# A change to a kernel

A Trainium2 kernel in Tile. Each change is traced through the code before it is run; then its result is given, and at the end why.

## The inputs

From the reference program:

~~~python
D_MODEL = 1024
BATCH = 1
SEQ = 1024
DEPTH = 1
DEC_BATCH = 1
DEC_SEQ = 32
PAST_LEN = 128
CHUNK = 64
N_PAST_CHUNKS = 8
ATT_HEADS = 8
ATT_HEAD_DIM = 64
ATT_WIDTH = ATT_HEADS * ATT_HEAD_DIM
MAX_REL = 256
REL_SIZE = MAX_REL + CHUNK
M_HEADS = 4
M_HEAD_DIM = 128
M_WIDTH = M_HEADS * M_HEAD_DIM
CONV_W = 4
D_FF = -(-8 * D_MODEL // (3 * 256)) * 256
IN_WIDTH = 3 * ATT_WIDTH + 4 * M_WIDTH + 2 * M_HEADS + 2 * D_MODEL
EPS = 1e-6
NEG = -1e30
kernel_name = 'hybrid_stream_bandattn_mlstm_step'
_drawn_inputs = setup_inputs
def setup_inputs(seed: int = 0) -> dict:
    key = jax.random.key(seed)
    ks = jax.random.split(key, 32)
    f32 = jnp.float32
    D = D_MODEL
    def nrm(k, shape, scale):
        return jax.random.normal(k, shape, f32) * scale
    pc = min(N_PAST_CHUNKS * CHUNK, PAST_LEN)
    b_if = jnp.concatenate([
        nrm(ks[14], (DEPTH, M_HEADS), 0.1),
        jnp.linspace(3.0, 6.0, M_HEADS, dtype=f32)[None, :] + nrm(ks[15], (DEPTH, M_HEADS), 0.1),
    ], axis=-1)
    return {
        'x_prompt': nrm(ks[0], (BATCH, SEQ, D), 1.0),
        'x_sample': nrm(ks[1], (DEC_BATCH, DEC_SEQ, D), 1.0),
        'cache_k': nrm(ks[2], (DEPTH, DEC_BATCH, pc, ATT_HEADS, ATT_HEAD_DIM), 1.0),
        'cache_v': nrm(ks[3], (DEPTH, DEC_BATCH, pc, ATT_HEADS, ATT_HEAD_DIM), 1.0),
        'state_conv': nrm(ks[4], (DEPTH, DEC_BATCH, CONV_W - 1, 2 * M_WIDTH), 1.0),
        'state_C': nrm(ks[5], (DEPTH, DEC_BATCH, M_HEADS, M_HEAD_DIM, M_HEAD_DIM), 1.0),
        'state_n': nrm(ks[6], (DEPTH, DEC_BATCH, M_HEADS, M_HEAD_DIM), 1.0),
        'state_m': nrm(ks[7], (DEPTH, DEC_BATCH, M_HEADS), 1.0),
        'c_prompt': nrm(ks[8], (BATCH, D), 1.0),
        'c_sample': nrm(ks[9], (DEC_BATCH, D), 1.0),
        'w_ada': nrm(ks[10], (DEPTH, D, 6 * D), 0.5 * D ** -0.5),
        'b_ada': nrm(ks[11], (DEPTH, 6 * D), 0.02),
        'g_mix': 1.0 + nrm(ks[12], (DEPTH, D), 0.02),
        'w_in': nrm(ks[13], (DEPTH, D, IN_WIDTH), D ** -0.5),
        'b_if': b_if,
        'conv_w': nrm(ks[16], (DEPTH, CONV_W, 2 * M_WIDTH), CONV_W ** -0.5),
        'conv_b': nrm(ks[17], (DEPTH, 2 * M_WIDTH), 0.02),
        'rel_bias': nrm(ks[18], (DEPTH, ATT_HEADS, REL_SIZE), 0.5),
        'mh_gain': 1.0 + nrm(ks[19], (DEPTH, M_WIDTH), 0.02),
        'w_br_att': nrm(ks[20], (DEPTH, ATT_WIDTH, D), ATT_WIDTH ** -0.5),
        'w_br_mlstm': nrm(ks[21], (DEPTH, M_WIDTH, D), M_WIDTH ** -0.5),
        'w_out': nrm(ks[22], (DEPTH, D, D), D ** -0.5),
        'g_ffn': 1.0 + nrm(ks[23], (DEPTH, D), 0.02),
        'w_gate_up': nrm(ks[24], (DEPTH, D, 2 * D_FF), D ** -0.5),
        'w_down': nrm(ks[25], (DEPTH, D_FF, D), D_FF ** -0.5),
        'g_final': 1.0 + nrm(ks[26], (D,), 0.02),
    }
def setup_inputs(seed=0):
    import zlib
    import numpy as np
    out = dict(_drawn_inputs(seed))
    spreads = {}
    factors = {'cache_k': 3.1, 'rel_bias': 4.908, 'mh_gain': 28.668, 'g_ffn': 8.0, 'g_final': 7.47}
    for name, (base, spread) in spreads.items():
        noise = np.random.default_rng([zlib.crc32(name.encode()), seed]).standard_normal(out[name].shape)
        drawn = base * np.exp(spread * noise) if base else spread * noise
        out[name] = jnp.asarray(drawn.astype(out[name].dtype))
    for name, factor in factors.items():
        out[name] = (out[name] * factor).astype(out[name].dtype)
    return out
~~~

## The kernel

This version passes the check below. Parts that the changes do not touch are left out, as marked.

~~~python
from contextlib import ExitStack
import concourse.bass as bass
import concourse.tile as tile
from concourse import mybir
from concourse.masks import make_identity
from concourse._compat import with_exitstack
F32 = mybir.dt.float32
F32R = mybir.dt.float32r
BF16 = mybir.dt.bfloat16
AF = mybir.ActivationFunctionType
ALU = mybir.AluOpType
ENG = mybir.EngineType
PSUM = bass.MemoryType.PSUM
DRAM = bass.MemoryType.DRAM
P = 128
D = 1024
S = 1024
TS = 32
T = S + TS
NT = 352
TILES = [(0, NT), (NT, 2 * NT), (2 * NT, 3 * NT)]
KD = D // P
H = 8
DH = 64
MH = 4
DFF = 2816
NF = DFF // P
EPS = 1e-6
BIG = 1e30
WIN = 640
FLEN = 767
NB = 9
NC = NB * MH
QA, KA, VA, QM, KM, VM, OM, GT, GA, GM = 0, 512, 1024, 1536, 2048, 2560, 3072, 3584, 3592, 4616
R_ADA, R_GMIX, R_GFFN, R_GAIN, R_CW, R_CB, R_C = 0, 48, 56, 64, 68, 100, 108
PASSES = ((0, 0), (1, 0), (0, 1))
def col_segments(lo, hi):
    out = []
    if lo < S:
        out.append((0, lo, min(hi, S)))
    if hi > S:
        out.append((1, max(lo, S), hi))
    return out
class Weights:
    def __init__(self):
        self.blocks = []
        self.loaded = self.split_n = self.done = 0
    def add(self, block):
        self.blocks.append(block)
    def advance(self):
        blocks = self.blocks
        n = len(blocks)
        while self.done < n and blocks[self.done][2] == 0:
            self.done += 1
        while True:
            if self.split_n < min(n, self.done + 2) and self.split_n < self.loaded:
                x = blocks[self.split_n]
                x[3] = x[1](x[3])
                self.split_n += 1
            elif self.loaded < min(n, self.split_n + 3):
                x = blocks[self.loaded]
                x[3] = x[0]()
                self.loaded += 1
            else:
                return
    def use(self, w):
        self.advance()
        assert any(w is x for x in self.blocks[self.done:self.split_n])
        return w[3]
    def used(self, w):
        w[2] -= 1
class Side:
    def __init__(self):
        self.jobs = []
        self.later = []
    def start(self, gen, steps, ticks):
        job = [gen, steps / ticks, 0.0]
        self.jobs.append(job)
        return job
    def step(self, job):
        try:
            next(job[0])
            return True
        except StopIteration:
            self.jobs.remove(job)
            return False
    def tick(self):
        for job in list(self.jobs):
            job[2] += job[1]
            while job[2] >= 1.0 and job in self.jobs:
                job[2] -= 1.0
                self.step(job)
    def drain(self, job):
        while job in self.jobs:
            self.step(job)
    def flush(self):
        todo, self.later = self.later, []
        for fn in todo:
            fn()
# ... lines 100 to 109 left out
):
# ... lines 111 to 116 left out
    cp = ctx.enter_context(tc.tile_pool(name="const", bufs=1))
    slots = ctx.enter_context(tc.tile_pool(name="slots", bufs=16))
    wraw = ctx.enter_context(tc.tile_pool(name="wraw", bufs=3))
    wsp = ctx.enter_context(tc.tile_pool(name="wsp", bufs=2))
    tmp = ctx.enter_context(tc.tile_pool(name="tmp", bufs=4))
    dr = ctx.enter_context(tc.tile_pool(name="scratch", bufs=1, space=DRAM))
    mm = ctx.enter_context(tc.tile_pool(name="mm", bufs=3, space=PSUM))
    ps = ctx.enter_context(tc.tile_pool(name="ps", bufs=1, space=PSUM))
# ... lines 125 to 127 left out
    def nm(s):
        uid[0] += 1
        return f"{s}_{uid[0]}"
    def slot(shape, dt=F32):
        return slots.tile(shape, dt, tag="s", name=nm("s"))
    def tmpt(shape=(P, T), dt=F32):
        return tmp.tile(list(shape), dt, tag="t", name=nm("t"))
    def mmt():
        return mm.tile([P, 512], F32, tag="mm", name=nm("mm"))
    def ps_s():
        return ps.tile([P, 1024], F32, tag="S", name=nm("psS"))
    def ps_t():
        return ps.tile([P, 1024], F32, tag="PT", name=nm("psT"))
    def ps_v():
        return ps.tile([P, 512], F32, tag="pv", name=nm("psV"))
    def f(ap):
        return ap.bitcast(F32)
    side = Side()
    W = Weights()
    ident = cp.tile([P, P], F32, name="ident")
    make_identity(nc, ident)
    ones = cp.tile([P, 2], F32, name="ones")
    pool.memset(ones, 1.0)
    mhalf = cp.tile([P, 16], F32, name="mhalf")
# ... lines 152 to 169 left out
    NR = R_C + 16
    cols = cp.tile([P, NR], F32, name="cols")
    csil = cp.tile([P, 2, KD], F32, name="csil")
    csr = cp.tile([P, KD, 4], F32R, name="csr")
    def param_cols():
        pt = ps_v()
        pe.transpose(pt[:, :NR], prow[:NR], ident[:NR, :NR])
        dve.tensor_copy(cols, pt[:, :NR])
        act.activation(csil, cols[:, R_C:R_C + 16].rearrange("p (c k) -> p c k", c=2), AF.Silu)
        csk = csil.rearrange("p c k -> p k c")
        dve.tensor_copy(csr[:, :, 0:2], csk)
        dve.tensor_tensor(csr[:, :, 2:4], csk, f(csr[:, :, 0:2]), op=ALU.subtract)
    def bc2(ap):
        return ap.unsqueeze(1).to_broadcast([P, 2, KD])
    def bcast_cols(dst, col, widths, base):
        at, i = base, 0
        while i < len(widths):
            pt = mmt()
            o, start = 0, at
            while i < len(widths) and o + widths[i] <= 512:
                n = widths[i]
                pe.matmul(pt[:, o:o + n], col[:n, i:i + 1].to_broadcast([n, P]), ident[:n, :n],
# ... lines 192 to 196 left out
    ssq = cp.tile([P, NB], F32, name="ssq")
    pool.memset(ssq, 1.0)
    rstd = cp.tile([P, NB], F32, name="rstd")
    xres = dr.tile([KD, P, T], F32, name="xres")
# ... lines 201 to 205 left out
    def square_sum(i):
        n = P if i < 8 else TS
        src = xtok[i] if i < 8 else xsm
        junk = tmpt((P, D), BF16)
        dve.tensor_tensor_reduce(junk[:n], src, src, 1.0, 0.0, ALU.mult, ALU.add, ssq[:n, i:i + 1])
    def x_transposes(g, j):
        pt = mmt()
        for i in range(4):
            pe.transpose(pt[:, i * P:(i + 1) * P], xtok[g * 4 + i][:, j * P:(j + 1) * P], ident)
        act.activation(xTs[j][:, g * 512:(g + 1) * 512], pt, AF.Copy)
# ... lines 216 to 227 left out
    pool.tensor_scalar(ssq, ssq, 1.0 / D, EPS, op0=ALU.mult, op1=ALU.add)
    pool.tensor_tensor(rstd, ssq, mhalf[:, :NB], op=ALU.pow)
    param_cols()
    RB = tmpt()
# ... lines 232 to 247 left out
    for b in range(2):
        act.activation(arow[:, b * 1024:(b + 1) * 1024], psA[b][:4], AF.Copy)
    pt = ps_v()
    for b in range(16):
        pe.transpose(pt[:, 4 * b:4 * b + 4], arow[:, b * P:(b + 1) * P], ident[:4, :4])
    acol = cp.tile([P, 64], F32, name="acol")
    dve.tensor_copy(acol, pt[:, :64])
    ac3 = acol.rearrange("p (b c) -> p c b", c=4)
    amod = cp.tile([P, 2, 16], F32, name="amod")
    dve.tensor_tensor(amod, ac3[:, 0:2], ac3[:, 2:4], op=ALU.add)
    sh1 = cp.tile([P, 2, KD], F32, name="sh1")
    s1 = cp.tile([P, 2, KD], F32, name="s1")
# ... lines 260 to 264 left out
    def first_h(j):
        h = slot([P, 2, T], F32R)
        hp = tmpt()
        for c, a, b in col_segments(0, T):
            act.activation(h[:, 0, a:b], xTs[j][:, a:b], AF.Identity, bias=sh1[:, c, j:j + 1],
                           scale=s1[:, c, j:j + 1])
            pool.tensor_scalar(hp[:, a:b], xTs[j][:, a:b], s1[:, c, j:j + 1], sh1[:, c, j:j + 1],
                               op0=ALU.mult, op1=ALU.add)
        dve.tensor_tensor(h[:, 1], hp, f(h[:, 0]), op=ALU.subtract)
        hs.append(h)
    def weight(parts, nk, uses=3, cuts=1):
        def load():
            raw = wraw.tile([P, KD, P], F32, tag="wraw", name=nm("wraw"))
            k = 0
            for src in parts:
                n = src.shape[0] // P
                sp.dma_start(raw[:, k:k + n], src.rearrange("(k p) c -> p k c", p=P))
                k += n
            return raw
        def split(raw):
            wt = wsp.tile([P, 2, KD, P], F32R, tag="wsp", name=nm("wsp"))
            for c in range(cuts):
                ks = slice(c * nk // cuts, (c + 1) * nk // cuts)
                act.activation(wt[:, 0, ks], raw[:, ks], AF.Copy)
                eng = pool if cuts > 1 else dve
                eng.tensor_tensor(wt[:, 1, ks], raw[:, ks], f(wt[:, 0, ks]), op=ALU.subtract)
            return wt
        return [load, split, uses, None]
    def unit(w, w0, xt, lo, hi, last=True):
        wt = W.use(w)
        pt = mmt()
        n = len(xt)
        for k in range(n):
            for q, (a, b) in enumerate(PASSES):
                pe.matmul(pt[:, :hi - lo], wt[:, a, w0 + k], xt[k][:, b, lo:hi],
                          start=(k == 0 and q == 0), stop=(k == n - 1 and q == 2))
            if k == n // 2:
                side.flush()
            if k % 2 == 1:
                side.tick()
        if last:
            W.used(w)
        return pt[:, :hi - lo]
    def split_to(dst, src, lo, hi):
        act.activation(dst[:, 0, lo:hi], src, AF.Copy)
        dve.tensor_tensor(dst[:, 1, lo:hi], src, f(dst[:, 0, lo:hi]), op=ALU.subtract)
    gp_cm = tc.tile_pool(name="gates", bufs=1)
    gp = gp_cm.__enter__()
    att_cm = tc.tile_pool(name="att", bufs=2)
    ap_ = att_cm.__enter__()
    ya_d = dr.tile([4, P, T], F32, name="ya_d")
    rb_d = dr.tile([H, P, FLEN], F32, name="rb_d")
    g_d = dr.tile([16, P, T], F32, name="g_d")
    m_d = dr.tile([NC, P], F32, name="m_d")
    def w_cols(c0):
        return weight([w_in[:, c0:c0 + P]], KD)
    plan = []
    att_q, att_k, att_v, vst_t, kf_t, vf_t = {}, {}, {}, {}, {}, {}
    def k_block(hp):
        w = w_cols(KA + hp * P)
        def run():
            kt = att_k[hp] = slot([P, 2, T], F32R)
            kf = ap_.tile([P, T - 512], F32, tag="kf", name=nm("kf"), bufs=1)
            for lo, hi in TILES:
                pt = unit(w, 0, hs, lo, hi)
                split_to(kt, pt, lo, hi)
                a = max(lo, 512)
                if a < hi:
                    act.activation(kf[:, a - 512:hi - 512], pt[:, a - lo:], AF.Copy)
            W.advance()
            side.later.append(lambda: k_tail(hp, kf))
        run.w = w
        return run
    def k_tail(hp, kf):
        pt = mmt()
        for i in range(4):
            pe.transpose(pt[:, i * P:(i + 1) * P], kf[:, i * P:(i + 1) * P], ident)
        put_tokens(pt, new_k_p, hp)
        pt = mmt()
        pe.transpose(pt[:TS, :P], kf[:, 512:], ident)
        stg = ap_.tile([P, 4, P], F32, tag="stg", name=nm("stg"), bufs=2)
        dve.tensor_copy(stg[:TS, 0], pt[:TS, :P])
        sp.dma_start(new_k_s[0, 0].rearrange("t h d -> t (h d)")[:, hp * P:(hp + 1) * P], stg[:TS, 0])
    def put_tokens(pt, out, hp):
        stg = ap_.tile([P, 4, P], F32, tag="stg", name=nm("stg"), bufs=2)
        act.activation(stg, pt.rearrange("p (i c) -> p i c", i=4), AF.Copy)
        sp.dma_start(out[0, 0].rearrange("(i p) h d -> p i (h d)", p=P)[:, :, hp * P:(hp + 1) * P], stg)
    def v_block(hp):
        w = w_cols(VA + hp * P)
        def run():
            vf = tmpt()
            for lo, hi in TILES:
                pt = unit(w, 0, hs, lo, hi)
                act.activation(vf[:, lo:hi], pt, AF.Copy)
            W.advance()
            side.later.append(lambda: v_tail(hp, vf))
        run.w = w
        return run
    def v_tail(hp, vf):
        vt = att_v[hp] = slot([P, 2, KD, P], F32R)
        vst = vst_t[hp] = ap_.tile([TS, 2, P], F32R, tag="vst", name=nm("vst"))
# ... lines 366 to 374 left out
        pt = mmt()
        pe.transpose(pt[:TS, :P], vf[:, S:T], ident)
        stg = ap_.tile([P, 4, P], F32, tag="stg", name=nm("stg"), bufs=2)
# ... lines 378 to 381 left out
    def q_block(hp):
        w = w_cols(QA + hp * P)
        def run():
            qt = att_q[hp] = slot([P, 2, T], F32R)
            for lo, hi in TILES:
                pt = unit(w, 0, hs, lo, hi)
                act.activation(qt[:, 0, lo:hi], pt, AF.Copy, scale=DH ** -0.5)
                dve.scalar_tensor_tensor(qt[:, 1, lo:hi], pt, DH ** -0.5, f(qt[:, 0, lo:hi]),
                                         op0=ALU.mult, op1=ALU.subtract)
        run.w = w
        return run
    def gate_block(g, j):
        w = w_cols((GA, GM)[g] + j * P)
        def run():
            raw = tmpt()
            for lo, hi in TILES:
                pt = unit(w, 0, hs, lo, hi)
                act.activation(raw[:, lo:hi], pt, AF.Copy)
            sp.dma_start(g_d[2 * j + g], raw)
        run.w = w
        return run
    ckv_t = []
    def cache_kv():
# ... lines 405 to 410 left out
        pt = mmt()
# ... lines 412 to 419 left out
    def rel_bias_tile(h):
        bt = ap_.tile([P, WIN], F32, tag="bias", name=nm("bias"))
        base = rb_d[h]
        sp.dma_start(bt, bass.AP(base.tensor, base.offset + 127, [[FLEN - 1, P], [1, WIN]]))
        pool.memset(bt[0:64, 576:640], -BIG)
        pool.memset(bt[64:128, 0:64], -BIG)
        return bt
    def attention(hp):
# ... lines 428 to 432 left out
        def scores(it):
# ... lines 434 to 439 left out
            st = ap_.tile([P, WIN], F32, tag="st", name=nm("st"), bufs=3)
            mx = ap_.tile([P, 4], F32, tag="mx", name=nm("mx"), bufs=4)
            if qi < 8:
                n, q0 = P, qi * P
                k0 = max(0, q0 - 512)
                w = q0 + P - k0
                parts = [(0, 0, w)] if w <= 512 else [(0, 0, w // 2), (512, w // 2, w)]
                for o, a, b in parts:
                    for q, (x, y) in enumerate(PASSES):
                        pe.matmul(sc[:, o:o + b - a], qt[hd, x, q0:q0 + P], kt[hd, y, k0 + a:k0 + b],
                                  start=(q == 0), stop=(q == 2))
                so, bi, sv = st[:, :w], bt[:, WIN - w:], sc[:, :w]
                if len(parts) == 2:
                    so = so.rearrange("p (a b) -> p a b", a=2)
                    bi = bi.rearrange("p (a b) -> p a b", a=2)
                    sv = sc.rearrange("p (a b) -> p a b", a=2)[:, :, :w // 2]
            else:
                n, w = TS, P + TS
                for q, (x, y) in enumerate(PASSES):
# ... lines 459 to 466 left out
        def normalise(st, mx, n, w):
            dve.reciprocal(mx[:n, 3:4], mx[:n, 2:3])
            pool.tensor_scalar(st[:n, :w], st[:n, :w], mx[:n, 3:4], 1.0, op0=ALU.mult, op1=ALU.mult)
        def transposed(st, n, w):
            pT = ps_t()
            pv = ap_.tile([P, 2, WIN], F32R, tag="pT", name=nm("pT"))
            if n == P:
                for b in range(w // P):
                    pe.transpose(pT[:, b * P:(b + 1) * P], st[:, b * P:(b + 1) * P], ident)
                cuts = [(P, 0, w)]
            else:
                pe.transpose(pT[:, :TS], st[:TS, :P], ident[:TS, :TS])
                pe.transpose(pT[:TS, TS:2 * TS], st[:TS, P:w], ident[:TS, :TS])
# ... lines 480 to 483 left out
        def low_part(pT, pv, cuts):
            for m, a, b in cuts:
                dve.tensor_tensor(pv[:m, 1, a:b], pT[:m, a:b], f(pv[:m, 0, a:b]), op=ALU.subtract)
        def values(it, pv, w):
            hh, qi = it
            hd = slice(hh * DH, (hh + 1) * DH)
            if qi % 4 == 0:
                yps[0] = ps_v()
            yp = yps[0]
            if qi < 8:
# ... lines 494 to 500 left out
                if qi % 4 == 3:
                    act.activation(yaT[hd, q0 - 384:q0 + P], yp[:DH], AF.Copy)
            else:
                c0 = (2 * hp + hh) * DH
                for q, (x, y) in enumerate(PASSES):
# ... lines 506 to 509 left out
        items = [(hh, qi) for hh in range(2) for qi in range(9)]
        n = len(items)
        sts, pvs = {}, {}
        for i in range(n + 3):
            if 0 <= i - 2 < n:
                st, mx, m, w = sts.pop(i - 2)
                pT, pv, cuts = transposed(st, m, w)
                pvs[i - 2] = (pv, w)
# ... lines 518 to 523 left out
            if 0 <= i - 3:
                values(items[i - 3], *pvs.pop(i - 3))
            yield
        sp.dma_start(ya_d[hp], yaT)
        if "ya" in dbg:
            sp.dma_start(dbg["ya"][hp], yaT)
    ATT_STEPS = 21
    GT9 = gp.tile([P, NB, 8], F32, name="gates9")
    bif = gp.tile([P, 8], F32, name="bif")
    scol = gp.tile([P, 24], F32, name="scol")
    vms = gp.tile([TS, 2, 2, P + 1], F32, name="vms")
    gw = gp.tile([P, 6, NC], F32, name="gw")
    gt = gp.tile([NC, 7, P], F32, name="gt")
    mrow = gp.tile([1, 4, NC], F32, name="mrow")
    mcol = gp.tile([NC, 2], F32, name="mcol")
    wc = gp.tile([P, 4, NC], F32, name="wc")
    ncv = gp.tile([P, 6, KD], F32, name="ncv")
    tri = gp.tile([P, P], F32, name="tri")
    maskbig = gp.tile([P, P], F32, name="maskbig")
# ... lines 543 to 556 left out
        pt = mmt()
# ... lines 558 to 560 left out
    def vm_block(pr):
        wd = 256 + (8 if pr == 0 else 0)
        def load():
            raw = slot([P, KD, 264])
            sp.dma_start(raw[:, :, :256],
                         w_in[:, VM + pr * 256:VM + (pr + 1) * 256].rearrange("(k p) c -> p k c", p=P))
            if pr == 0:
                sp.dma_start(raw[:, :, 256:264], w_in[:, GT:GT + 8].rearrange("(k p) c -> p k c", p=P))
            return raw
        def split(raw):
            wh, wl = slot([P, KD, 264], F32R), slot([P, KD, 264], F32R)
            act.activation(wh[:, :, :wd], raw[:, :, :wd], AF.Copy)
            dve.tensor_tensor(wl[:, :, :wd], raw[:, :, :wd], f(wh[:, :, :wd]), op=ALU.subtract)
            return wh, wl
        w = [load, split, NB, None]
        def run():
            vp = vm[pr] = slot([P, 8, 2, P + 1])
            pool.memset(vp[:, :, :, P:P + 1], 1.0)
            for i in range(NB):
                whl = W.use(w)
                n = P if i < 8 else TS
                pt = mmt()
                for k in range(KD):
                    for q, (a, b) in enumerate(PASSES):
                        pe.matmul(pt[:n, :wd], hs[k][:, a, i * P:i * P + n], whl[b][:, k, :wd],
                                  start=(k == 0 and q == 0), stop=(k == KD - 1 and q == 2))
                    if k == KD // 2:
                        side.flush()
                    if k % 2 == 1:
                        side.tick()
                W.used(w)
                dst = vp[:, i, :, :P] if i < 8 else vms[:, pr, :, :P]
                act.activation(dst, pt[:n, :256].rearrange("p (h c) -> p h c", h=2), AF.Copy)
                if pr == 0:
                    dve.tensor_tensor(GT9[:n, i], pt[:n, 256:264], bif[:n], op=ALU.add)
            W.advance()
            if pr == 0:
                gate_jobs.append(side.start(gate_math(), 1, 1))
        run.w = w
        return run
    gate_jobs = []
    def gcol(i):
        return gw[:, i].rearrange("p (b h) -> p b h", b=NB)
    def gate_math():
        fx = GT9[:, :, 4:8]
# ... lines 606 to 615 left out
        dve.tensor_tensor(z2, z, z, op=ALU.mult)
        yield
        dve.tensor_scalar(acc, z2, 1.0 / 17.0, 1.0 / 15.0, op0=ALU.mult, op1=ALU.add)
        for c in (13, 11, 9, 7, 5, 3, 1):
            dve.tensor_tensor(acc, acc, z2, op=ALU.mult)
            dve.tensor_scalar(acc, acc, 1.0 / c, None, op0=ALU.add)
            yield
        dve.tensor_tensor(acc, acc, z, op=ALU.mult)
        yield
        dve.tensor_scalar(acc, acc, 2.0, None, op0=ALU.mult)
        dve.scalar_tensor_tensor(lf, fx, 0.0, acc, op0=ALU.min, op1=ALU.subtract)
        yield
        dve.memset(gw[32:64, 0, 32:36], 0.0)
        dve.memset(gw[64:128, 0, 32:36], 0.0)
        pt = mmt()
        pe.matmul(pt[:, :NC], tri, gw[:, 0], start=True, stop=True)
        dve.tensor_copy(gw[:, 4], pt[:, :NC])
        yield
        dve.tensor_tensor(cs, GT9[:, :, 0:4], bcs, op=ALU.subtract)
        yield
        dve.memset(gw[32:64, 5, 32:36], -BIG)
        dve.memset(gw[64:128, 5, 32:36], -BIG)
        pt = mmt()
        pe.transpose(pt[:NC, 0:P], gw[:, 5], ident)
        pe.transpose(pt[:NC, P:2 * P], gw[:, 4], ident)
        dve.tensor_copy(gt[:, 0:2], pt[:NC, :2 * P].rearrange("p (a t) -> p a t", a=2))
        yield
        cT, bT, PM, M, WI, EN, WS = (gt[:, i] for i in range(7))
        dve.tensor_tensor_scan(PM, cT, cT, -3.0e38, op0=ALU.max, op1=ALU.max)
        yield
        pt = mmt()
        pe.transpose(pt[:1, 0:NC], PM[:, P - 1:P], ident[:NC, :NC])
        pe.transpose(pt[:1, 64:64 + NC], bT[:, P - 1:P], ident[:NC, :NC])
        dve.tensor_copy(mrow[:, 0], pt[:1, 0:NC])
        yield
        dve.tensor_copy(mrow[:, 1], pt[:1, 64:64 + NC])
        yield
        dve.memset(mrow[:, 3, 0:4], 0.0)
        sp.dma_start(mrow[:, 3, 32:36], state_m[0])
        for h in range(MH):
            dve.tensor_tensor_scan(mrow[:, 2, h:32:4], mrow[:, 0, h:32:4], mrow[:, 1, h:32:4], 0.0,
                                   op0=ALU.max, op1=ALU.add)
        dve.tensor_copy(mrow[:, 3, 4:32], mrow[:, 2, 0:28])
        yield
        dve.tensor_tensor(mrow[:, 2, 32:36], mrow[:, 0, 32:36], mrow[:, 3, 32:36], op=ALU.max)
        yield
        dve.tensor_tensor(mrow[:, 2, 32:36], mrow[:, 2, 32:36], mrow[:, 1, 32:36], op=ALU.add)
        yield
        sp.dma_start(new_m_p[0], mrow[:, 2, 28:32])
        sp.dma_start(new_m_s[0], mrow[:, 2, 32:36])
        pt = mmt()
        pe.matmul(pt[:NC, 0:1], mrow[:, 3], ones[:1, 0:1], start=True, stop=True)
        dve.tensor_copy(mcol[:, 0:1], pt[:NC, 0:1])
        yield
        dve.tensor_scalar(M, PM, mcol[:, 0:1], None, op0=ALU.max)
        sp.dma_start(m_d, M)
        dve.tensor_scalar(mcol[:, 1:2], M[:, P - 1:P], -1.0, None, op0=ALU.mult)
        act.activation(WI, M, AF.Exp, bias=mcol[:, 0:1], scale=-1.0)
        yield
        dve.tensor_tensor(EN, M, bT, op=ALU.add)
        yield
        act.activation(EN, EN, AF.Exp, scale=-1.0)
        yield
        act.activation(WS, cT, AF.Exp, bias=mcol[:, 1:2])
        yield
        dve.tensor_scalar(WS, WS, P ** -0.5, None, op0=ALU.mult)
        pt = mmt()
        for i, r in enumerate((WI, EN, WS)):
            pe.transpose(pt[:, i * NC:(i + 1) * NC], r, ident[:NC, :NC])
        pe.matmul(pt[:, 3 * NC:4 * NC], WI[:, P - 1:P].to_broadcast([NC, P]), ident[:NC, :NC],
                  start=True, stop=True)
        dve.tensor_copy(wc, pt[:, :4 * NC].rearrange("p (a c) -> p a c", a=4))
        yield
    def conv_block(b):
        w = w_cols(QM + b * P)
        def run():
            h = b % MH
            if qk[h] is None:
                qk[h] = slot([P, 2, T])
            xin = tmpt((P, 3 + S + 3 + TS))
            pool.memset(xin[:, 0:3], 0.0)
            pool.tensor_copy(xin[:, S + 3:S + 6], scol[:, b::8])
            for lo, hi in TILES:
                pt = unit(w, 0, hs, lo, hi)
                for c, x, y in col_segments(lo, hi):
                    act.activation(xin[:, x + 3 + 3 * c:y + 3 + 3 * c], pt[:, x - lo:y - lo], AF.Copy)
            W.advance()
            conv_jobs.append(side.start(conv_tail(b, xin, qk[h][:, b // 4]), 5, 10))
        run.w = w
        return run
    conv_jobs = []
    def conv_tail(b, xin, dst):
        cuts = ((dst[:, 0:S], 0, S), (dst[:, S:T], S + 3, TS))
# ... lines 709 to 712 left out
        pool.tensor_copy(ncv[:, 3:6, b], xin[:, S + 3 + TS:])
        yield
        for j in range(1, 4):
            for o, x0, n in cuts:
                dve.scalar_tensor_tensor(o, xin[:, x0 + j:x0 + j + n],
                                         cols[:, R_CW + 8 * j + b:R_CW + 8 * j + b + 1], o,
                                         op0=ALU.mult, op1=ALU.add)
            yield
        act.activation(dst, dst, AF.Silu)
        yield
    mp_t = []
    def mlstm(pr):
        mp = mp_t[0]
        h0 = 2 * pr
        C = mp.tile([P, 2, P + 1], F32, tag="C", name=nm("C"), bufs=3)
        pool.memset(C, 0.0)
        st = {"C": C}
        hT = slot([P, 2, T])
        hm_n[pr] = hT
        def state_out(C, oc, on):
            for hh in range(2):
                sp.dma_start(oc[0, 0, h0 + hh], C[:, hh, :P])
                sp.dma_start(on[0, 0, h0 + hh:h0 + hh + 1].rearrange("o d -> d o"), C[:, hh, P:P + 1])
        def first(i):
            n = P if i < 8 else TS
            t0 = i * P
            mb = mp.tile([P, 2, P], F32, tag="mb", name=nm("mb"), bufs=3)
            r0 = i * 4 + h0
            src = m_d[r0:r0 + 2]
            sp.dma_start(mb, bass.AP(src.tensor, src.offset, [[0, P], [P, 2], [1, P]]))
            pa = ps_s()
            for hh in range(2):
                pe.matmul(pa[:n, hh * P:hh * P + n], qk[h0 + hh][:, 1, t0:t0 + n], qk[h0 + hh][:, 0, t0:t0 + n],
                          start=True, stop=True)
                pe.transpose(pa[:n, 512 + hh * P:512 + (hh + 1) * P], qk[h0 + hh][:, 1, t0:t0 + n], ident)
            Wt = mp.tile([P, 2, P], F32, tag="W", name=nm("W"), bufs=3)
            for hh in range(2):
                r = r0 + hh
                dve.scalar_tensor_tensor(Wt[:n, hh, :n], mb[:n, hh, :n], gw[:n, 5, r:r + 1], maskbig[:n, :n],
                                         op0=ALU.subtract, op1=ALU.max)
            act.activation(Wt[:n, :, :n], Wt[:n, :, :n], AF.Exp, scale=-1.0)
            kw = mp.tile([P, 2, P], F32, tag="kw", name=nm("kw"))
            for hh in range(2):
                r = r0 + hh
                act.activation(kw[:n, hh], pa[:n, 512 + hh * P:512 + (hh + 1) * P], AF.Copy,
                               scale=wc[:n, 2, r:r + 1])
            return pa, Wt, kw, n, t0
        def weigh(pa, Wt, n):
            sv = pa[:n, :256].rearrange("p (h t) -> p h t", h=2)[:, :, :n]
            dve.scalar_tensor_tensor(Wt[:n, :, :n], sv, P ** -0.5, Wt[:n, :, :n], op0=ALU.mult, op1=ALU.mult)
        def second(i, Wt, kw, n, t0):
            if i == 8:
                state_out(st["C"], new_C_p, new_n_p)
                C = st["C"] = mp.tile([P, 2, P + 1], F32, tag="C", name=nm("C"), bufs=3)
                for hh in range(2):
                    sp.dma_start(C[:, hh, :P], state_C[0, 0, h0 + hh])
                    sp.dma_start(C[:, hh, P:P + 1], state_n[0, 0, h0 + hh:h0 + hh + 1].rearrange("o d -> d o"))
            C = st["C"]
            v = vm[pr][:, i] if i < 8 else vms[:, pr]
            r0 = i * 4 + h0
            pn, pc = ps_t(), ps_v()
            for hh in range(2):
                pe.matmul(pn[:n, 512 + hh * 129:512 + (hh + 1) * 129], qk[h0 + hh][:, 0, t0:t0 + n], C[:, hh],
                          start=True, stop=True)
            for hh in range(2):
                pe.matmul(pc[:, hh * 129:(hh + 1) * 129], kw[:n, hh], v[:n, hh], start=True, stop=True)
            for hh in range(2):
                pe.matmul(pn[:n, hh * 129:(hh + 1) * 129], Wt[:n, hh, :n], v[:n, hh], start=True, stop=True)
            num = mp.tile([P, 2, P + 1], F32, tag="num", name=nm("num"), bufs=3)
            for hh in range(2):
                r = r0 + hh
                act.activation(num[:n, hh], pn[:n, 512 + hh * 129:512 + (hh + 1) * 129], AF.Copy,
                               scale=wc[:n, 0, r:r + 1])
            Cn = mp.tile([P, 2, P + 1], F32, tag="C", name=nm("C"), bufs=3)
            for hh in range(2):
                r = r0 + hh
                dve.scalar_tensor_tensor(Cn[:, hh], C[:, hh], wc[:, 3, r:r + 1], pc[:, hh * 129:(hh + 1) * 129],
                                         op0=ALU.mult, op1=ALU.add)
            st["C"] = Cn
            dve.tensor_tensor(num[:n], num[:n], pn[:n, :258].rearrange("p (h c) -> p h c", h=2), op=ALU.add)
            dn = mp.tile([P, 4, 2], F32, tag="dn", name=nm("dn"), bufs=3)
            den = num[:n, :, P]
            dve.scalar_tensor_tensor(dn[:n, 0], den, -1.0, den, op0=ALU.mult, op1=ALU.max)
            dve.tensor_tensor(dn[:n, 0], dn[:n, 0], wc[:n, 1, r0:r0 + 2], op=ALU.max)
            dve.reciprocal(dn[:n, 1], dn[:n, 0])
            sq = mp.tile([P, P], F32, tag="sq", name=nm("sq"))
            for hh in range(2):
                act.activation(sq[:n], num[:n, hh, :P], AF.Square, scale=dn[:n, 1, hh:hh + 1],
                               accum_out=dn[:n, 2, hh:hh + 1])
            pool.tensor_scalar(dn[:n, 2], dn[:n, 2], 1.0 / P, EPS, op0=ALU.mult, op1=ALU.add)
            pool.tensor_tensor(dn[:n, 3], dn[:n, 2], mhalf[:n, 0:2], op=ALU.pow)
            return num, dn
        def third(num, dn, n, t0):
            pt = ps_v()
            for hh in range(2):
                dve.tensor_scalar(num[:n, hh, :P], num[:n, hh, :P], dn[:n, 1, hh:hh + 1], dn[:n, 3, hh:hh + 1],
                                  op0=ALU.mult, op1=ALU.mult)
                pe.transpose(pt[:, hh * P:hh * P + n], num[:n, hh, :P], ident[:n, :n])
            for hh in range(2):
                act.activation(hT[:, hh, t0:t0 + n], pt[:, hh * P:hh * P + n], AF.Copy,
                               scale=cols[:, R_GAIN + h0 + hh:R_GAIN + h0 + hh + 1])
        a, b = {}, {}
        for i in range(NB + 2):
            if i < NB:
                a[i] = first(i)
            if 0 <= i - 2:
                num, dn, n, t0 = b.pop(i - 2)
                third(num, dn, n, t0)
            yield
            if i < NB:
                weigh(a[i][0], a[i][1], a[i][3])
            if 0 <= i - 1 < NB:
                _, Wt, kw, n, t0 = a.pop(i - 1)
                b[i - 1] = second(i - 1, Wt, kw, n, t0) + (n, t0)
            yield
        state_out(st["C"], new_C_s, new_n_s)
    ML_STEPS = 2 * (NB + 2)
    amod2 = cp.tile([P, 4, 2, KD], F32, name="amod2")
    gt1, sh2, s2, gt2 = (amod2[:, i] for i in range(4))
    def ada_rest():
        for ch in range(8):
            ac = tmpt((P, 2, 512))
            for k in range(KD):
                wa = gp.tile([P, 512], F32, tag="wa", name=nm("wa"), bufs=2)
                sp.dma_start(wa, w_ada[k * P:(k + 1) * P, 2 * D + ch * 512:2 * D + (ch + 1) * 512])
                for c in range(2):
                    if k == 0:
                        dve.tensor_scalar(ac[:, c], wa, csil[:, c, 0:1], None, op0=ALU.mult)
                    else:
                        dve.scalar_tensor_tensor(ac[:, c], wa, csil[:, c, k:k + 1], ac[:, c],
                                                 op0=ALU.mult, op1=ALU.add)
                yield
            pt = mmt()
            for c in range(2):
                for j in range(4):
                    o = c * 4 + j
                    pe.matmul(pt[:, o:o + 1], ac[:, c, j * P:(j + 1) * P], ones[:, 0:1], start=True, stop=True)
            r0 = R_ADA + 2 * KD + ch * 4
            dve.tensor_tensor(amod2[:, ch // 2, :, (ch % 2) * 4:(ch % 2 + 1) * 4],
                              pt[:, :8].rearrange("p (c k) -> p c k", c=2),
                              cols[:, r0:r0 + 4].unsqueeze(1).to_broadcast([P, 2, 4]), op=ALU.add)
            yield
        dve.tensor_scalar(s2, s2, 1.0, None, op0=ALU.add)
        dve.tensor_tensor(s2, s2, bc2(cols[:, R_GFFN:R_GFFN + KD]), op=ALU.mult)
    ADA_STEPS = 72
    om = [None, None]
    ym, ya = [], []
    def om_block(b):
        w = w_cols(OM + b * P)
        def run():
            if b % 2 == 0:
                om[b // 2] = slot([P, 2, T])
            for lo, hi in TILES:
                pt = unit(w, 0, hs, lo, hi)
                act.activation(om[b // 2][:, b % 2, lo:hi], pt, AF.Copy)
        run.w = w
        return run
    def branch_operands():
        for b in range(4):
            o = om[b // 2][:, b % 2]
            act.activation(o, o, AF.Sigmoid)
            dve.tensor_tensor(o, o, hm_n[b // 2][:, b % 2], op=ALU.mult)
            y = slot([P, 2, T], F32R)
            yield
            split_to(y, o, 0, T)
            ym.append(y)
            yield
        if "ym" in dbg:
            for h in range(MH):
                sp.dma_start(dbg["ym"][h], om[h // 2][:, h % 2])
        for b in range(4):
            raw = tmpt()
            sp.dma_start(raw, ya_d[b])
            y = slot([P, 2, T], F32R)
            split_to(y, raw, 0, T)
            ya.append(y)
            yield
    BR_STEPS = 12
    def chain(*gens):
        for g in gens:
            yield from g
    def b_qkv(hp):
        return [k_block(hp), v_block(hp), q_block(hp)]
    gates = [(g, j) for j in range(KD) for g in range(2)]
    def b_gates(a, b):
        return [gate_block(g, j) for g, j in gates[a:b]]
    def mix(a, b):
        out = []
        for i, x in enumerate(a):
            out.append(x)
            out += b[i * len(b) // len(a):(i + 1) * len(b) // len(a)]
        return out
    def open_mls():
        att_cm.__exit__(None, None, None)
        mls_cm = tc.tile_pool(name="mls", bufs=2)
        mp_t.append(mls_cm.__enter__())
        mp_t.append(mls_cm)
    def after_mls():
        pt = mmt()
        pe.transpose(pt[:48, :P], ncv, ident)
        ncr = tmpt((48, P))
        dve.tensor_copy(ncr, pt[:48, :P])
        sp.dma_start(new_conv_p[0, 0].rearrange("j (r c) -> (j r) c", c=P), ncr[0:24])
        sp.dma_start(new_conv_s[0, 0].rearrange("j (r c) -> (j r) c", c=P), ncr[24:48])
    nothing = lambda: None
    segs = [
        (nothing, b_qkv(0), None, 0),
        (nothing, mix(b_qkv(1), b_gates(0, 2)), lambda: attention(0), ATT_STEPS),
        (nothing, mix(b_qkv(2), b_gates(2, 4)), lambda: attention(1), ATT_STEPS),
        (nothing, mix(b_qkv(3), b_gates(4, 6)), lambda: attention(2), ATT_STEPS),
        (mlstm_setup, [vm_block(0), conv_block(0), conv_block(4), conv_block(1), conv_block(5)],
         lambda: attention(3), ATT_STEPS),
        (open_mls, [vm_block(1), conv_block(2), conv_block(6), conv_block(3), conv_block(7)],
         lambda: mlstm(0), ML_STEPS),
        (after_mls, [om_block(b) for b in range(4)] + b_gates(6, 16),
         lambda: chain(mlstm(1), branch_operands()), ML_STEPS + BR_STEPS + 2),
    ]
    for _, blocks, _, _ in segs:
        for run in blocks:
            W.add(run.w)
    w_merge = [weight([w_bra[:, j * P:(j + 1) * P], w_brm[:, j * P:(j + 1) * P]], KD) for j in range(KD)]
    parts = [TILES[:2], TILES[2:]]
    w_o = [[weight([w_out[:, j * P:(j + 1) * P]], KD, len(p), 3 - len(p)) for j in range(KD)] for p in parts]
    groups = [range(0, 6), range(6, 12), range(12, 17), range(17, 22)]
    w_f, w_d = {}, {}
    for gi, grp in enumerate(groups):
        for fb in grp:
            w_f[fb] = (weight([w_gu[:, fb * P:(fb + 1) * P]], KD),
                       weight([w_gu[:, DFF + fb * P:DFF + (fb + 1) * P]], KD))
        for pi, p in enumerate(parts if gi == len(groups) - 1 else [TILES]):
            for j in range(KD):
                w_d[gi, pi, j] = weight([w_down[grp[0] * P:(grp[-1] + 1) * P, j * P:(j + 1) * P]], len(grp), len(p))
    for w in w_merge + w_o[0] + w_o[1]:
        W.add(w)
    for gi, grp in enumerate(groups):
        for fb in grp:
            W.add(w_f[fb][0])
            W.add(w_f[fb][1])
        for pi in range(2 if gi == len(groups) - 1 else 1):
            for j in range(KD):
                W.add(w_d[gi, pi, j])
    W.advance()
    cache_kv()
    for j in range(KD):
        first_h(j)
    if "h" in dbg:
        for j in range(KD):
            for c in range(2):
                sp.dma_start(dbg["h"][j, :, c], f(hs[j][:, c]))
    for i, (before, blocks, gen, steps) in enumerate(segs):
        before()
        job = None
        if i == 1:
            ada = side.start(ada_rest(), ADA_STEPS, 330)
        if gen is not None:
            job = side.start(gen(), steps, 12 * len(blocks) - 4)
        for run in blocks:
            run()
        for c in conv_jobs + gate_jobs:
            side.drain(c)
        if job:
            side.drain(job)
    side.drain(ada)
    side.flush()
    mp_t[1].__exit__(None, None, None)
    gp_cm.__exit__(None, None, None)
    x2p = ctx.enter_context(tc.tile_pool(name="x2p", bufs=1))
    x2 = [x2p.tile([P, T], F32, name=f"x2_{j}") for j in range(KD)]
    merged = []
    for j in range(KD):
        ga, gm = tmpt(), tmpt()
        sp.dma_start(ga, g_d[2 * j])
        sp.dma_start(gm, g_d[2 * j + 1])
        sp.dma_start(x2[j], xres[j])
# ... lines 987 to 999 left out
    def modulate(j, lo, hi):
        hp = x2p.tile([P, NT], F32, tag="sl", name=nm("hp"), bufs=4)
        for c, a, b in col_segments(lo, hi):
            hv = hp[:, a - lo:b - lo]
            dve.scalar_tensor_tensor(hv, x2[j][:, a:b], s2[:, c, j:j + 1], rb2[:, a:b], op0=ALU.mult, op1=ALU.mult)
            act.activation(h2[j][:, 0, a:b], hv, AF.Identity, bias=sh2[:, c, j:j + 1])
            dve.scalar_tensor_tensor(h2[j][:, 1, a:b], hv, sh2[:, c, j:j + 1], f(h2[j][:, 0, a:b]),
                                     op0=ALU.add, op1=ALU.subtract)
    def second_norm(tiles):
        a0, a1 = tiles[0][0], tiles[-1][1]
        subs = [(a, min(a + P, a1)) for a in range(a0, a1, P)]
        pt = ps_v()
        rs = x2p.tile([P, 2, 8], F32, tag="rs", name=nm("rs"), bufs=2)
        dve.memset(rs[:, 0], 1.0)
# ... lines 1014 to 1020 left out
        for j in range(KD):
            if len(h2) <= j:
                h2.append(slot([P, 2, T], F32R))
            for lo, hi in tiles:
                modulate(j, lo, hi)
                yield
    for pi, tiles in enumerate(parts):
        if pi == 1:
            job = side.start(second_norm(parts[0]), 18, 24)
        for j in range(KD):
            for lo, hi in tiles:
# ... lines 1032 to 1037 left out
                else:
                    sq = x2p.tile([P, NT], F32, tag="sl", name=nm("sq2"), bufs=4)
                    act.activation(sq, x2[j][:, lo:hi], AF.Square)
                    pool.tensor_tensor(ss[:, lo:hi], ss[:, lo:hi], sq, op=ALU.add)
        if pi == 1:
            side.drain(job)
    if "x2" in dbg:
        for j in range(KD):
# ... lines 1046 to 1048 left out
    def finish(a, b):
        n = b - a
        py = ps_s() if (a // P) % 2 == 0 else ps_t()
        for j in range(KD):
            pe.transpose(py[:n, j * P:(j + 1) * P], x2[j][:, a:b], ident)
        st = x2p.tile([P, 2], F32, tag="fst", name=nm("fst"), bufs=2)
        y = tmpt((P, D))
        act.activation(y[:n], py[:n], AF.Square, accum_out=st[:n, 0:1])
        pool.tensor_scalar(st[:n, 0:1], st[:n, 0:1], 1.0 / D, EPS, op0=ALU.mult, op1=ALU.add)
        pool.tensor_tensor(st[:n, 1:2], st[:n, 0:1], mhalf[:n, 0:1], op=ALU.pow)
        dve.scalar_tensor_tensor(y[:n], py[:n], st[:n, 1:2], gB[:n], op0=ALU.mult, op1=ALU.mult)
        sp.dma_start(y_prompt[0, a:b] if a < S else y_sample[0], y[:n])
    def finish_some(ranges):
        for a, b in ranges:
            finish(a, b)
            yield
    def gate_unit(fb, t):
        lo, hi = t
        pg = unit(w_f[fb][0], 0, h2, lo, hi)
        sl = x2p.tile([P, NT], F32, tag="sl", name=nm("sl"), bufs=4)
        act.activation(sl, pg, AF.Silu)
        return sl
    def up_unit(fb, t, sl, at):
        lo, hi = t
        pu = unit(w_f[fb][1], 0, h2, lo, hi)
        dve.tensor_tensor(sl, pu, sl, op=ALU.mult)
        split_to(at, sl, lo, hi)
    for gi, grp in enumerate(groups):
        acts = []
        for fb in grp:
            at = slot([P, 2, T], F32R)
            if fb == 0:
                job = side.start(second_norm(parts[1]), 10, 14)
                sl = [gate_unit(fb, t) for t in TILES[:2]]
                for t, x in zip(TILES[:2], sl):
                    up_unit(fb, t, x, at)
                side.drain(job)
                up_unit(fb, TILES[2], gate_unit(fb, TILES[2]), at)
            else:
                sl = [gate_unit(fb, t) for t in TILES]
                for t, x in zip(TILES, sl):
                    up_unit(fb, t, x, at)
            acts.append(at)
        last = gi == len(groups) - 1
        for pi, part in enumerate(parts if last else [TILES]):
            if pi == 1:
                job = side.start(finish_some([(i * P, (i + 1) * P) for i in range(5)]), 5, 20)
            for j in range(KD):
                for lo, hi in part:
# ... lines 1098 to 1101 left out
            if pi == 1:
                side.drain(job)
    for _ in finish_some([(i * P, (i + 1) * P) for i in range(5, 8)] + [(S, T)]):
        pass
_INS = ["x_prompt", "x_sample", "cache_k", "cache_v", "state_conv", "state_C", "state_n", "state_m",
        "c_prompt", "c_sample", "w_ada", "b_ada", "g_mix", "w_in", "b_if", "conv_w", "conv_b", "rel_bias",
        "mh_gain", "w_br_att", "w_br_mlstm", "w_out", "g_ffn", "w_gate_up", "w_down", "g_final"]
_KV = (1, 1, 512, H, DH)
_OUTS = [(1, S, D), (1, TS, D), _KV, _KV, (1, 1, 3, D), (1, 1, MH, P, P), (1, 1, MH, P), (1, 1, MH),
         (1, 1, TS, H, DH), (1, 1, TS, H, DH), (1, 1, 3, D), (1, 1, MH, P, P), (1, 1, MH, P), (1, 1, MH)]
def kernel(**inputs):
# ... lines 1113 to 1119 left out
    for name in _INS:
# ... lines 1121 to 1125 left out
        args.append(nc.dram_tensor(f"in_{name}_dram", a.shape, _mybir.dt.from_np(a.dtype), kind="ExternalInput").ap())
    for i, shape in enumerate(_OUTS):
        args.append(nc.dram_tensor(f"out_{i}_dram", shape, F32, kind="ExternalOutput").ap())
    with _tile.TileContext(nc) as tc:
        hybrid_stream_step(tc, *args)
    r = _run(nc, [arrays], core_ids=[0])
    return tuple(r.results[0][f"out_{i}_dram"] for i in range(len(_OUTS)))
~~~

## The check

Each version is built for the chip and then run in the instruction-level simulator with its race detector on. The run must end, and the outputs must be finite and agree with the reference within bounds. A version can fail by a data race, a semaphore race, a deadlock, NaN or inf, wrong values, a read of memory that it has not written, or a refusal by the build. The simulator fills memory that was never written with NaN and refuses most reads of bytes that still belong to an earlier tile. Tile gives a tile its slot at its first write; tiles of one tag take their slots in the order in which the code first writes them, while other ready work may be reordered; a deadlock over slots is found when the kernel is built.

## Change 1, to the kernel above

~~~diff
--- before.py
+++ after.py
@@ -73,8 +73,8 @@
     def __init__(self):
         self.jobs = []
         self.later = []
-    def start(self, gen, steps, ticks):
-        job = [gen, steps / ticks, 0.0]
+    def start(self, gen, steps, ticks, delay=0):
+        job = [gen, steps / ticks, -delay * steps / ticks]
         self.jobs.append(job)
         return job
     def step(self, job):
@@ -627,6 +627,7 @@
         yield
         dve.memset(gw[32:64, 0, 32:36], 0.0)
         dve.memset(gw[64:128, 0, 32:36], 0.0)
+        yield
         pt = mmt()
         pe.matmul(pt[:, :NC], tri, gw[:, 0], start=True, stop=True)
         dve.tensor_copy(gw[:, 4], pt[:, :NC])
@@ -635,6 +636,7 @@
         yield
         dve.memset(gw[32:64, 5, 32:36], -BIG)
         dve.memset(gw[64:128, 5, 32:36], -BIG)
+        yield
         pt = mmt()
         pe.transpose(pt[:NC, 0:P], gw[:, 5], ident)
         pe.transpose(pt[:NC, P:2 * P], gw[:, 4], ident)
@@ -642,6 +644,7 @@
         yield
         cT, bT, PM, M, WI, EN, WS = (gt[:, i] for i in range(7))
         dve.tensor_tensor_scan(PM, cT, cT, -3.0e38, op0=ALU.max, op1=ALU.max)
+        yield
         yield
         pt = mmt()
         pe.transpose(pt[:1, 0:NC], PM[:, P - 1:P], ident[:NC, :NC])
@@ -663,6 +666,7 @@
         yield
         sp.dma_start(new_m_p[0], mrow[:, 2, 28:32])
         sp.dma_start(new_m_s[0], mrow[:, 2, 32:36])
+        yield
         pt = mmt()
         pe.matmul(pt[:NC, 0:1], mrow[:, 3], ones[:1, 0:1], start=True, stop=True)
         dve.tensor_copy(mcol[:, 0:1], pt[:NC, 0:1])
@@ -679,6 +683,7 @@
         act.activation(WS, cT, AF.Exp, bias=mcol[:, 1:2])
         yield
         dve.tensor_scalar(WS, WS, P ** -0.5, None, op0=ALU.mult)
+        yield
         pt = mmt()
         for i, r in enumerate((WI, EN, WS)):
             pe.transpose(pt[:, i * NC:(i + 1) * NC], r, ident[:NC, :NC])
@@ -724,6 +729,8 @@
     def mlstm(pr):
         mp = mp_t[0]
         h0 = 2 * pr
+        for job in conv_jobs + gate_jobs:
+            side.drain(job)
         C = mp.tile([P, 2, P + 1], F32, tag="C", name=nm("C"), bufs=3)
         pool.memset(C, 0.0)
         st = {"C": C}
@@ -778,7 +785,7 @@
                 pe.matmul(pc[:, hh * 129:(hh + 1) * 129], kw[:n, hh], v[:n, hh], start=True, stop=True)
             for hh in range(2):
                 pe.matmul(pn[:n, hh * 129:(hh + 1) * 129], Wt[:n, hh, :n], v[:n, hh], start=True, stop=True)
-            num = mp.tile([P, 2, P + 1], F32, tag="num", name=nm("num"), bufs=3)
+            num = mp.tile([P, 2, P + 1], F32, tag="num", name=nm("num"), bufs=4)
             for hh in range(2):
                 r = r0 + hh
                 act.activation(num[:n, hh], pn[:n, 512 + hh * 129:512 + (hh + 1) * 129], AF.Copy,
@@ -802,23 +809,28 @@
             pool.tensor_scalar(dn[:n, 2], dn[:n, 2], 1.0 / P, EPS, op0=ALU.mult, op1=ALU.add)
             pool.tensor_tensor(dn[:n, 3], dn[:n, 2], mhalf[:n, 0:2], op=ALU.pow)
             return num, dn
-        def third(num, dn, n, t0):
-            pt = ps_v()
+        def scaled(num, dn, n):
             for hh in range(2):
                 dve.tensor_scalar(num[:n, hh, :P], num[:n, hh, :P], dn[:n, 1, hh:hh + 1], dn[:n, 3, hh:hh + 1],
                                   op0=ALU.mult, op1=ALU.mult)
+        def third(num, n, t0):
+            pt = ps_v()
+            for hh in range(2):
                 pe.transpose(pt[:, hh * P:hh * P + n], num[:n, hh, :P], ident[:n, :n])
             for hh in range(2):
                 act.activation(hT[:, hh, t0:t0 + n], pt[:, hh * P:hh * P + n], AF.Copy,
                                scale=cols[:, R_GAIN + h0 + hh:R_GAIN + h0 + hh + 1])
-        a, b = {}, {}
-        for i in range(NB + 2):
+        a, b, c = {}, {}, {}
+        for i in range(NB + 3):
             if i < NB:
                 a[i] = first(i)
-            if 0 <= i - 2:
+            if 0 <= i - 3:
+                third(*c.pop(i - 3))
+            yield
+            if 0 <= i - 2 < NB:
                 num, dn, n, t0 = b.pop(i - 2)
-                third(num, dn, n, t0)
-            yield
+                scaled(num, dn, n)
+                c[i - 2] = (num, n, t0)
             if i < NB:
                 weigh(a[i][0], a[i][1], a[i][3])
             if 0 <= i - 1 < NB:
@@ -826,7 +838,7 @@
                 b[i - 1] = second(i - 1, Wt, kw, n, t0) + (n, t0)
             yield
         state_out(st["C"], new_C_s, new_n_s)
-    ML_STEPS = 2 * (NB + 2)
+    ML_STEPS = 2 * (NB + 3)
     amod2 = cp.tile([P, 4, 2, KD], F32, name="amod2")
     gt1, sh2, s2, gt2 = (amod2[:, i] for i in range(4))
     def ada_rest():
@@ -841,7 +853,7 @@
                     else:
                         dve.scalar_tensor_tensor(ac[:, c], wa, csil[:, c, k:k + 1], ac[:, c],
                                                  op0=ALU.mult, op1=ALU.add)
-                yield
+                    yield
             pt = mmt()
             for c in range(2):
                 for j in range(4):
@@ -854,7 +866,7 @@
             yield
         dve.tensor_scalar(s2, s2, 1.0, None, op0=ALU.add)
         dve.tensor_tensor(s2, s2, bc2(cols[:, R_GFFN:R_GFFN + KD]), op=ALU.mult)
-    ADA_STEPS = 72
+    ADA_STEPS = 136
     om = [None, None]
     ym, ya = [], []
     def om_block(b):
@@ -963,13 +975,13 @@
         before()
         job = None
         if i == 1:
-            ada = side.start(ada_rest(), ADA_STEPS, 330)
+            ada = side.start(ada_rest(), ADA_STEPS, 400)
         if gen is not None:
-            job = side.start(gen(), steps, 12 * len(blocks) - 4)
+            ticks = sum(4 * run.w[2] for run in blocks)
+            delay = 13 if i >= 5 else 0
+            job = side.start(gen(), steps, ticks - delay - 4, delay)
         for run in blocks:
             run()
-        for c in conv_jobs + gate_jobs:
-            side.drain(c)
         if job:
             side.drain(job)
     side.drain(ada)
~~~

### Trace

1. The diff, in order.
- `Side.start`: a `delay`; the credit begins at `-delay * steps / ticks`.
- `gate_math`: bare `yield`s added before several `pt = mmt()`.
- `mlstm`: its first step drains `conv_jobs + gate_jobs`.
- `num`: bufs 3 to 4 in pool `mls`, `[P, 2, 129]` F32.
- `third` split into `scaled` (dve) and `third` (pe, act); loop of NB + 3 trips; dict `c`; `ML_STEPS` 24.
- `ada_rest`: `yield` moves inside the loop over c; `ADA_STEPS` 136, over 400 ticks.
- Segment loop: ticks from `run.w[2]`, a delay of 13 for i >= 5, and `for c in conv_jobs + gate_jobs: side.drain(c)` removed.

2. Tick arithmetic. `unit` ticks at k = 1, 3, 5, 7, so a block with three units gives 12 ticks. `vm_block` has uses NB = 9, so 36. `4 * run.w[2]` gives 12 and 36, matching. The list is read before any `W.used`, so the counts are whole. Segment 5 has 36 + 4*12 = 84 ticks; the job gets 84 - 13 - 4 = 67. No divisor is zero: segments 1 to 3 give 56.

3. Can the nested drain inside `tick` break? `tick` walks `list(self.jobs)`, and the inner loop tests `job in self.jobs`, so a job finished by the nested drain is skipped. `conv_jobs` and `gate_jobs` never hold the mlstm job itself, so no generator re-enters itself. `step` removes by value, but each job's generator is distinct. Closed.

4. The gate yields. Each sits between a write and a new `mmt()`; no `mm` tile is held over an added yield. After `dve.tensor_scalar(WS, ...)`, WI, EN and WS live in `gt`, a bufs=1 tile that no other printed code writes. Tile tracks the accesses. Closed.

5. The mlstm pipeline. Trip 0: `first(0)`, weigh(0). Trip 1: `first(1)`, weigh(1), second(0), b[0]. Trip 2: scaled(0), c[0], second(1). Trip 3: `first(3)`, third(0), scaled(1), second(2). Trip 10: third(7), scaled(8); `0 <= 8 < NB` holds. Trip 11: third(8), and `i - 2 = 9` is shut out by `< NB`. Every dict entry is popped once. At second(2), num tiles 1 and 2 are live beside the evacuated 0; four slots cover that. `dn` is last read in `scaled`, before the next `second`, so three suffice. `scaled` writes num before `third` transposes it. `ps_v` has one slot: the tile of `third` is read by its two activations before `pc` in `second` is written in program order. Trips 12 * 2 yields = 24 = `ML_STEPS`. The extra num tile is 1032 bytes of data a partition; a total cannot be formed from the printed lines, and the growth is small.

6. `ada_rest`: the yield is inside `for c`, so 16 per chunk plus one after the matmuls: 17 * 8 = 136. At c = 0, k = 0, `ac[:, 0]` is written; `ac[:, 1]` at the next step, before any read. `ac` is now held about 50 ticks. Could four later `tmpt` first writes fall inside that life? Of the printed `tmpt()` calls, a chunk from tick 200 to about 247 meets the xin tiles at 216, 228 and 240; the fourth xin tile is at 252. A chunk from about 303 to 347 meets 312, 324 and 336. Three later tiles fit with four slots. Total ticks from segment 1 are 180 + 168 + 168 = 516, above 400, and `side.drain(ada)` remains. Closed.

7. Is mlstm(0) fed? Its rate is 24/67 = 0.358, its start credit -4.66, so the first step falls on tick 16 of segment 5, inside `vm_block(1)`. Then `conv_jobs` holds tails 0, 4, 1, 5, the inputs of qk[0] and qk[1], and `gate_jobs` the gate job; all are drained before `m_d`, `gw` and `wc` are read. Closed. mlstm(1) starts in segment 6 and drains all eight conv tails before reading qk[2] and qk[3]. Closed for that reader.

8. Which other readers leaned on the removed end-of-segment drain? `open_mls` closes `att`; the printed parts of the conv and gate jobs use tmp, slots and `gp` tiles, not `att`. `after_mls` is the other: it is segment 6's `before`, and it does `pe.transpose(pt[:48, :P], ncv, ident)`. All of `ncv` is read: 6 * 8 = 48 columns. The printed writer is in `conv_tail`: `pool.tensor_copy(ncv[:, 3:6, b], xin[:, S + 3 + TS:])`, run at a tail's first step.

9. Has each tail taken its first step by then? Segment 5 order: vm_block(1), conv_block(2), (6), (3), (7). Tail 3 is started before conv_block(7), whose 12 ticks at 0.5 give six steps, so it finishes. Tail 7 is created at the very end of conv_block(7)'s `run`, by `conv_jobs.append(side.start(conv_tail(b, ...), 5, 10))`. No block follows in the segment, so no tick follows. A generator body runs nothing until its first `next`.

10. Does anything step tail 7 before `after_mls`? `side.drain(job)` steps only the mlstm(0) job: its body is `while job in self.jobs: self.step(job)`. The new drain inside mlstm(0) ran at tick 16, when tail 7 did not exist, as the sum `conv_jobs + gate_jobs` was built then. mlstm(1) is only created after `before()`, and starts after its delay. So the transpose is issued in program order ahead of the copy into `ncv[:, 3:6, 7]`.

11. Could Tile's tracking repair this? It orders accesses as the program gives them: here a read, then a later write, so the write waits for the read. It supplies no data. `ncv` is a `gp` tile with bufs=1; no printed line writes column 7 earlier. Lines 543 to 556 and 709 to 712 are left out in part; the latter lie inside `conv_tail` and so have not run for b = 7 either. If an unseen line had filled `ncv`, the outputs `new_conv_p` and `new_conv_s` would still take stale numbers for block 7.

12. What the transpose meets: bytes for j = 3..5, b = 7 that no instruction has written, filled with NaN by the simulator or still another tile's. They go through PSUM into `ncr` and by DMA to `new_conv_s`. The missing first half goes to `new_conv_p` likewise, if lines 709 to 712 are its writer.

13. Weighing. The drain removal at the end of segment 5 is certain on every schedule, since it fixes instruction order itself. The first event is a read of unwritten `ncv` columns by the PE transpose; NaN in two outputs would be its consequence, and wrong finite values would need a hidden initialisation. The other changes close. The forecast is failure by a read of memory never written.

Verdict before the run: it reads memory that it has not written, or goes out of bounds (chance of passing: 4 in 100).

### Result

The version produced NaN or inf.

~~~text
NonfiniteError: mm_905_6682 has 768 nan elements, 12.5%
~~~

## Trying a fix

Steps 8 to 10 of the trace found this fault. mm_905_6682 is the `mmt()` tile of `after_mls`: 768 is 6 columns of `ncv` for b = 7 times 128, and 12.5% of 48 * 128. Conv tails need draining before that transpose.

~~~diff
--- before.py
+++ after.py
@@ -921,4 +921,6 @@
         mp_t.append(mls_cm)
     def after_mls():
+        for job in conv_jobs:
+            side.drain(job)
         pt = mmt()
         pe.transpose(pt[:48, :P], ncv, ident)
~~~

Tail 7 is created before `after_mls` and will now write all six of its `ncv` columns before the transpose reads them. The early-drain change stays: `mlstm` still drains its own inputs. No tile or space is added, and the tail's `xin` is released earlier in program order than before. The other reader, `mlstm(1)`, starts later still. What remains is a second fault in later code that the stopped run never reached. Chance of passing: 90 in 100.

The patched version passed the check.

The run confirms the repair: with the drain in `after_mls` the check passed, though the patched version was not run on a chip. That all six columns of tail 7 come from `conv_tail` rests partly on left-out lines. The patch cures the fault and keeps the rest of the change, but finishes the whole tail where its first step would do, giving up its overlap with segment 6. The rows could instead be transposed after `mlstm(1)`'s own drain.

## Why change 1 failed

The rule comes from the code: a generator body runs nothing until stepped, and Tile orders accesses as the program gives them without supplying data. In the passing kernel the loop at the end of each segment ran every conv tail before the next `before()`. A chip would be harmed too: by the code, block 7's rows of `new_conv_p` and `new_conv_s` would take stale bytes (not run).

The trace in hindsight. Steps 9 and 10 decided it. Step 12 foresaw the NaN fill passing through PSUM. Step 13 is false in "failure by a read of memory never written": the check reported NaN in an `mm` tile. Step 6 is false in "from about 303 to 347" and "Three later tiles fit": at 136/400 that chunk ends at tick 119/0.34 = 350, and `ncr`, made at tick 348, is a fourth later tile. Its "from tick 200 to about 247" is false too: steps 69 to 85 of `ada_rest` fall on ticks 203 to 250. The build still gave a program, before and after the patch. The count of NaN elements and the passing patch settle step 12's "if": both halves of block 7 were unwritten, and draining the conv tails alone filled both, so the left-out lines of `conv_tail` write the first. The left-out `mlstm_setup` lines did not fill them.

To carry over. When a drain of background generators at a segment's end is moved into one consumer, list every other reader of what they write, including the next segment's `before()`, and check that each job, the last started included, has taken the step that writes what that reader reads.
